# A change to a kernel

A Trainium2 kernel in raw Bass. Each change is traced through the code before it is run; then its result is given, and at the end why.

## The inputs

From the reference program:

~~~python
D_MODEL = 1024
BATCH = 1
SEQ = 256
DEPTH = 1
D_MIX = D_MODEL
HEAD_DIM = 64
SB_HEADS = 8
SB_WIDTH = SB_HEADS * HEAD_DIM
SG_HEADS = 8
SG_WIDTH = SG_HEADS * HEAD_DIM
D_IN = 3 * SB_WIDTH + 2 * SG_WIDTH
CHUNK = 128
Q_BLOCK = 128
N_GROUPS = 4
EXPERTS_PER_GROUP = 8
TOP_K = 2
D_EXPERT = 512
EPS = 1e-6
DA_HEADS = 4
DA_DIM = 64
NSA_HEADS = 8
NSA_GROUPS = 2
NSA_DIM = 64
NSA_CMP_BLOCK = 32
NSA_SEL_BLOCK = 64
NSA_TOPN = 16
NSA_WINDOW = 512
NSA_CMP_HIDDEN = 256
MEM_LEN = 256
CA_HEADS = 4
CA_DIM = 128
PEER_HEADS = 8
PEER_NKEYS = 128
PEER_EXPERTS = PEER_NKEYS * PEER_NKEYS
PEER_DKEY = 256
PEER_TOPK = 16
PEER_CHUNK = 128
DA_QK = DA_HEADS * 2 * DA_DIM
DA_V = DA_HEADS * 2 * DA_DIM
NSA_Q = NSA_HEADS * NSA_DIM
NSA_KV = 6 * NSA_GROUPS * NSA_DIM
NSA_G = NSA_HEADS * 3
IN_SIZES = (DA_QK, DA_QK, DA_V, NSA_Q, NSA_KV, NSA_G, D_MODEL, D_MODEL)
IN_TOTAL = DA_QK * 2 + DA_V + NSA_Q + NSA_KV + NSA_G + 2 * D_MODEL
_drawn_inputs = setup_inputs
def setup_inputs(seed=0):
    out = dict(first_inputs(seed))
    for name, value in second_inputs(seed + 1).items():
        if name != "x":
            out[name + "_2"] = value
    return out
def setup_inputs(seed=0):
    import zlib
    import numpy as np
    out = dict(_drawn_inputs(seed))
    spreads = {}
    factors = {'sg_norm_g': 4.612,
     'b_spatial': 3.265,
     'sb_out_norm_g': 3.105,
     'sg_out_norm_g': 3.976,
     'ffn_norm_g': 2.678,
     'b_router_group': 4.22,
     'b_router_expert': 4.327,
     'norm_mix_2': 4.17,
     'diff_subln_2': 5.756,
     'nsa_cmp_pos_2': 3.514,
     'nsa_ck_w1_2': 2.689,
     'nsa_ck_w2_2': 2.679,
     'norm_cross_2': 8.0,
     'norm_mem_2': 8.0,
     'norm_ffn_2': 45.961,
     'norm_final_2': 8.027}
    for name, (base, spread) in spreads.items():
        noise = np.random.default_rng([zlib.crc32(name.encode()), seed]).standard_normal(out[name].shape)
        drawn = base * np.exp(spread * noise) if base else spread * noise
        out[name] = __import__('jax').numpy.asarray(drawn.astype(out[name].dtype))
    for name, factor in factors.items():
        out[name] = (out[name] * factor).astype(out[name].dtype)
    return out
~~~

## The kernel

This version passes the check below. Parts that the changes do not touch are left out, as marked.

~~~python
from contextlib import ExitStack
import concourse.bass as bass
from concourse import mybir
F32 = mybir.dt.float32
F32R = mybir.dt.float32r
U32 = mybir.dt.uint32
ALU = mybir.AluOpType
ACT = mybir.ActivationFunctionType
AX = mybir.AxisListType.X
EPS = 1e-6
SLOTS = 64
D = 1024
# ... lines 13 to 27 left out
    def at(self, name):
        return self.sem, self.value[name]
# ... lines 30 to 37 left out
    def at(self):
        return self.sem, self.count
class Bump:
    def __init__(self, t, lo, hi):
        self.t, self.at, self.hi = t, lo, hi
# ... lines 43 to 49 left out
def program(nc, x, const, small, rows, w_in, w_sp, w_out, w_r, w_gate, w_up, w_down, mem, w_in2, ck1, ck2,
            w_a, w_b, w_out2, w_cq, w_ckv, w_co, w_pq, subk, uv, gp, fin2, out):
    with ExitStack() as ctx:
# ... lines 53 to 74 left out
        PSt = ctx.enter_context(nc.psum_tensor("PS", [128, 8 * 512], F32))
# ... lines 76 to 105 left out
        LO.append(None)
        LO.append(None)
        LO.append(None)
        LO.append(None)
        LO.append(rounded("LOW", "Wk", 5120, 4096))
        LO.append(None)
# ... lines 112 to 121 left out
        for ex in range(32):
# ... lines 123 to 125 left out
        for name, src, slot, half in (
                ("b0", w_in2[0], 0, 0), ("b1", w_in2[1], 1, 1), ("b2", w_in2[2], 2, 0), ("b3", w_in2[3], 3, 1), ("b4", w_in2[4], 0, 0),
                ("b5", w_in2[5], 1, 1), ("b6", w_in2[6], 2, 0), ("b7", w_in2[7], 3, 1), ("ck0", ck1[0], 9, None), ("ck1", ck1[1], 0, None),
                ("b8", w_in2[8], 0, 0), ("b9", w_in2[9], 1, 1), ("wa", rows4(w_a), 2, 2),
                ("wb", rows4(w_b), 3, 3), ("kv0", w_ckv[0], 0, 0), ("kv1", w_ckv[1], 1, 1), ("o21", w_out2[1], 7, None),
                ("cq", w_cq[0], 0, None), ("co", rows4(w_co), 4, None), ("o20", w_out2[0], 1, None), ("pq0", w_pq[0], 5, None),
                ("pq1", w_pq[1], 3, None), ("pq2", w_pq[2], 9, None), ("pq3", w_pq[3], 0, None)):
            piece(name, src, slot, half)
        load_order = list(loads)
        def arrived(name):
            return loads[name][3]
        def raw(name):
            s = loads[name][1]
            return AR[:, s * 4096:s * 4096 + 4096] if s < 6 else (Wk[:, 4800:8896], XN[:, :], Wk[:, 5120:9216], EX8[:, :])[s - 6]
        def load_piece(sp, name, behind=2):
            i = load_order.index(name)
            if i >= behind:
                sp.wait_ge(*arrived(load_order[i - behind]))
            src, dst = loads[name][0], raw(name)
            to = dst.rearrange("p (a n) -> p a n", a=src.shape[1]) if len(src.shape) == 3 else dst
            sp.dma_start(to, src).then_inc(*(arrived(name)[0], 16))
        def high_quarters(act, name, steps, quarters=range(4), landed=None):
            act.wait_ge(*(landed or arrived(name)))
            w, hi = raw(name), HI[loads[name][2]][:, :]
            for k in quarters:
                cs = slice(1024 * k, 1024 * k + 1024)
                act.activation(hi[:, cs], w[:, cs], ACT.Copy).then_inc(*steps.up(f"{name}.{k}"))
        def low_quarters(eng, name, highs, steps, quarters=range(4)):
            w, hi, lo = raw(name), HI[loads[name][2]][:, :], LO[loads[name][1]][:, :]
            for k in quarters:
                cs = slice(1024 * k, 1024 * k + 1024)
                eng.wait_ge(*highs.at(f"{name}.{k}"))
                eng.tensor_tensor(lo[:, cs], w[:, cs], hi[:, cs].bitcast(F32), ALU.subtract).then_inc(*steps.up(f"{name}.{k}"))
        def mm(pe, o, l, r, start, stop):
            return pe.matmul(o, l, r, start=start, stop=stop, skip_group_check=True)
        wm_set = sem("wm_set")
        def spare(pe, b, n):
            for _ in range(n):
                mm(pe, P(b)[:, 0:256], WMt[:, 0:128], WMt[:, :], True, True)
        def tr(pe, o, i, n=128):
            return pe.transpose(o, i, ident[0:n, 0:n])
        def three(pe, o, lh, ll, rh, rl, first, last):
            mm(pe, o, lh, rh, first, False)
            mm(pe, o, lh, rl, False, False)
            return mm(pe, o, ll, rh, False, last)
        def halves_of(name):
            return (v[:, :].rearrange("p (c n) -> p c n", c=8) for v in (HI[loads[name][2]], LO[loads[name][1]]))
        def turned(pe, name, X, o, m, lows=None, xlows=None, tag=None):
            wh, wl = halves_of(name)
            ms = slice(m * 128, m * 128 + 128)
            for c in range(8):
                if lows and c % 2 == 0:
                    pe.wait_ge(*lows.at(f"{name}.{c // 2}"))
                if xlows and c % 2 == 0:
                    pe.wait_ge(*xlows.at(f"{tag}{c + 1}"))
                t = three(pe, o, wh[:, c, ms], wl[:, c, ms], X[0][:, c, :], X[1][:, c, :], c == 0, c == 7)
            return t
        def turned_pair(pe, name, X, lows, xlows, tag, steps, bank):
            wh, wl = halves_of(name)
# ... lines 185 to 190 stand in the diff
                    t = three(pe, P(bank + m)[:, 0:256], wh[:, c, ms], wl[:, c, ms], X[0][:, c, :], X[1][:, c, :], c == 0, c == 7)
                    if c == 7:
                        t.then_inc(*steps.up(f"q{m}"))
        def out_part_pe(pe, j, tt, cs):
            wh, wl = halves_of(f"out{j}")
            xs = slice(tt * 128, tt * 128 + 128)
            for c in cs:
                t = three(pe, P(4 + 2 * j + tt), X2[0][:, c, xs], X2[1][:, c, xs], wh[:, c, :], wl[:, c, :], c == 4, c == 3)
            return t
        def tokens(pe, name, X, o, tt, lows=None, xlows=None, tag=None, ncol=512):
            wh, wl = halves_of(name)
            xs = slice(tt * 128, tt * 128 + 128)
            for c in range(8):
                if lows and c % 2 == 0:
                    pe.wait_ge(*lows.at(f"{name}.{c // 2}"))
                if xlows and c % 2 == 0:
                    pe.wait_ge(*xlows.at(f"{tag}{c + 1}"))
                t = three(pe, o, X[0][:, c, xs], X[1][:, c, xs], wh[:, c, 0:ncol], wl[:, c, 0:ncol], c == 0, c == 7)
            return t
        def matvec(pe, o, lhs, rhs, n):
            for c in range(n):
                t = mm(pe, o, lhs(c), rhs(c), c == 0, c == n - 1)
            return t
        def turn_pe(pe, src, steps, name):
            for c in range(8):
                for tt in range(2):
                    o = P(c // 2)[:, (c % 2) * 256 + tt * 128:(c % 2) * 256 + tt * 128 + 128]
                    t = tr(pe, o, src[:, tt, c::8])
                if c % 2:
                    t.then_inc(*steps.up(f"{name}.{c // 2}"))
        def chunk(c):
            return P(c // 2)[:, (c % 2) * 256:(c % 2) * 256 + 256]
        def turn_act(act, X, gain, steps, tag, turned, name, cs=range(8)):
            for c in cs:
                if c % 2 == 0:
                    act.wait_ge(*turned.at(f"{name}.{c // 2}"))
                act.activation(X[0][:, c, :], chunk(c), ACT.Copy, scale=1.0 if gain is None else gain[:, c:c + 1]).then_inc(
# ... lines 228 to 234 stand in the diff
        def mean(dve, ss, width):
            return dve.tensor_scalar(ss, ss, 1.0 / width, EPS, ALU.mult, ALU.add)
        def square_sum(act, src, junk, ss):
            return act.activation(junk, src, ACT.Square, accum_out=ss)
        def square_sum_dve(dve, src, junk, ss):
            return dve.tensor_tensor_reduce(junk, src, src, 1.0, 0.0, ALU.mult, ALU.add, ss)
        def scaled(dve, o, i, s):
            return dve.tensor_scalar(o, i, s, None, ALU.mult)
        rms = Steps(sem("rms"), ["half", "x", "vg", "mixg", "mixb", "ffn", "end1", "o", "mem", "c0", "s0", "c1", "s1", "end2a", "end2b"])
        HALF = ST[:, 32:40]
        def rstd_pool(pool, mean_at, site, a, b):
            pool.wait_ge(*mean_at)
            pool.wait_ge(*rms.at("half"))
            pool.tensor_tensor(ST[:, a:b], ST[:, a:b], HALF[:, 0:b - a], ALU.pow).then_inc(*rms.up(site))
        own, a_own = Own(sem("dve_own")), Own(sem("act_own"))
        eights = lambda tag: [f"{tag}{c}" for c in range(8)]
        fours = lambda tag: [f"{tag}{m}" for m in range(4)]
        twos = lambda tag: [f"{tag}{t}" for t in range(2)]
        ld_in0 = sem("ld_in0")
        ld_x, ld_id, ld_sm, ld_co, ld_rw, ld_wr, ld_ws = (sem(f"ld_{n}") for n in ("x", "id", "sm", "co", "rw", "wr", "ws"))
        gated, broken = [f"m{c}" for c in range(4, 8)], fours("m")
        a_pe = Steps(sem("a_pe"), [*split_steps("turn"), *fours("q"), *fours("k"), "z0", "z1", "z2", *twos("g"), *twos("u"),
                                   "sum0", "sum1", "sum2", "space", *twos("v"), "turn2.2", "turn2.3", "pv", "turn2.0", "turn2.1",
                                   "r00", "r01", "r10", "r11"])
        a_act = Steps(sem("a_act"), ["sq", "xs0", "in0.0", *eights("x"), "in0.1", "in0.2", "in0.3", *split_steps("in1"), *fours("q"),
                                     *split_steps("in4"), *fours("k"), *split_steps("in3"), "abs", "exp", "ln0", "ln1", "ln2",
                                     *twos("g"), "sqv", *split_steps("in2"), *twos("u"), *split_steps("out0"), "e0", "e1", "e2", "sqg",
                                     *twos("v"), *gated, *split_steps("out1"), "sqb", *broken])
        a_dve = Steps(sem("a_dve"), ["ss", "mean", "xs1", "in0.0", *eights("x"), "in0.1", "in0.2", "in0.3", *split_steps("in1"),
                                     *split_steps("in4"),
                                     *split_steps("in3"), "gain", "sp0", "sp0m", "sp1", "sp2", "sp2m", "meanv", "vg", *split_steps("in2"),
                                     "min0", "min2", "mx0", "mx1", "mx0u", "mx1u", *split_steps("out0"), "meang", "msg", *gated,
                                     *split_steps("out1"), "meanb", "msb", *broken, "r00", "r01", "r10", "r11"])
        a_pool = Steps(sem("a_pool"), ["ws"])
        wk = Bump(Wk, 0, 9200)
        w2 = Bump(AR, 6 * 4096, 8 * 4096)
        aq, ak = (wk(1024, "p (m t) -> p m t", m=4) for _ in range(2))
        AV = wk(1024, "p (t n) -> p t n", t=2)
        WS = wk(1024, "p (h t) -> p h t", h=8)
        MX = wk(2048, "p (t n) -> p t n", t=2)
        U1 = wk(1024, "p (t n) -> p t n", t=2)
        SPL = w2(3072)
        T1 = w2(3072)
        VG = w2(1024, "p (t n) -> p t n", t=2)
        blocks = [(0, 0), (0, 1), (1, 1)]
        def mixers_sp(sp):
            sp.dma_start(H, x.rearrange("(t p) d -> p t d", p=128)).then_inc(ld_x, 16)
            sp.dma_start(CO[:, 0:128], const[:, 0:128]).then_inc(ld_id, 16)
            sp.dma_start(SM[:, :], small).then_inc(ld_sm, 16)
            sp.dma_start(raw("in0")[:, 0:1024], w_in[0][:, 0:1024]).then_inc(ld_in0, 16)
            sp.dma_start(raw("in0")[:, 1024:], w_in[0][:, 1024:]).then_inc(arrived("in0")[0], 16)
            for name in ("in1", "in4"):
                load_piece(sp, name)
            sp.dma_start(CO[:, 128:], const[:, 128:CO_WIDTH]).then_inc(ld_co, 16)
            sp.dma_start(WS, w_sp.rearrange("p (h t) -> p h t", h=8)).then_inc(ld_ws, 16)
            load_piece(sp, "in3")
            sp.dma_start(RW[:, 0:1536], rows).then_inc(ld_rw, 16)
            sp.dma_start(WR, w_r.rearrange("p (c n) -> p c n", c=8)).then_inc(ld_wr, 16)
            load_piece(sp, "eg0", len(load_order))
# ... lines 294 to 299 left out
        def mixers_pe(pe):
            pe.wait_ge(wm_set, 1)
            spare(pe, 6, 8)
            pe.wait_ge(*a_dve.at("mean"))
            spare(pe, 6, 8)
# ... lines 305 to 308 left out
            spare(pe, 6, 6)
# ... lines 310 to 475 left out
                    dve.tensor_tensor(v, v, bc(co["m01"].unsqueeze(1), [128, 8, 128]), ALU.mult).then_inc(*a_dve.up(f"sp{b}m"))
            dve.wait_ge(*a_act.at("sqv"))
            mean(dve, ST[:, 4:6], 512).then_inc(*a_dve.up("meanv"))
            dve.wait_ge(*rms.at("vg"))
            dve.wait_ge(ld_rw, 16)
            for tt in range(2):
                t = dve.scalar_tensor_tensor(VG[:, tt, :], VG[:, tt, :], ST[:, 4 + tt:5 + tt], rw["sg"], ALU.mult, ALU.mult)
            t.then_inc(*a_dve.up("vg"))
            low_quarters(dve, "in2", a_act, a_dve)
            for b in (0, 2):
                v, zv = (t.rearrange("p (h t) -> p h t", h=8) for t in (T1[:, b * 1024:(b + 1) * 1024], P(2 * b, 2)))
                dve.wait_ge(*a_pe.at(f"sum{b}"))
                dve.tensor_tensor(v, zv, bc(co["neg"].unsqueeze(1), [128, 8, 128]), ALU.min).then_inc(*a_dve.up(f"min{b}"))
            dve.wait_ge(*a_pe.at("space"))
            gate_rows = [MX[:, c, 512:].rearrange("p (h d) -> p h d", h=8) for c in range(2)]
            for c in range(2):
                o = P(0, 2).rearrange("p (h c d) -> p h c d", h=8, c=2)[:, :, c, :]
                dve.tensor_tensor(gate_rows[c], o, bc(sm["bsp"].unsqueeze(2), [128, 8, 64]), ALU.add).then_inc(*a_dve.up(f"mx{c}"))
            dve.wait_ge(*a_act.at("u1"))
            for c in range(2):
                u = U1[:, c, :].rearrange("p (h d) -> p h d", h=8)
                dve.wait_ge(*a_dve.at(f"mx{c}"))
                dve.tensor_tensor(gate_rows[c], gate_rows[c], u, ALU.mult).then_inc(*a_dve.up(f"mx{c}u"))
            low_quarters(dve, "out0", a_act, a_dve)
            dve.wait_ge(*a_act.at("sqg"))
            mean(dve, ST[:, 10:12], 512).then_inc(*a_dve.up("meang"))
            dve.wait_ge(*rms.at("mixg"))
            for tt in range(2):
                t = scaled(dve, MX[:, tt, 512:1024], MX[:, tt, 512:1024], ST[:, 10 + tt:11 + tt])
            t.then_inc(*a_dve.up("msg"))
            turn_dve(dve, X2, sm["g_mix"], a_act, a_dve, "m", range(4, 8))
            low_quarters(dve, "out1", a_act, a_dve)
            dve.wait_ge(*a_act.at("sqb"))
            mean(dve, ST[:, 8:10], 512).then_inc(*a_dve.up("meanb"))
            dve.wait_ge(*rms.at("mixb"))
            for tt in range(2):
                t = scaled(dve, MX[:, tt, 0:512], P(tt), ST[:, 8 + tt:9 + tt])
            t.then_inc(*a_dve.up("msb"))
            turn_dve(dve, X2, sm["g_mix"], a_act, a_dve, "m", range(4))
            for j in range(2):
                for tt in range(2):
                    h = H[:, tt, j * 512:(j + 1) * 512]
                    dve.wait_ge(*a_pe.at(f"r{j}{tt}"))
                    dve.tensor_tensor(h, P(4 + 2 * j + tt), h, ALU.add).then_inc(*a_dve.up(f"r{j}{tt}"))
        def mixers_pool(pool):
            pool.memset(HALF, -0.5).then_inc(*rms.up("half"))
            rstd_pool(pool, a_dve.at("mean"), "x", 0, 2)
            pool.wait_ge(ld_ws, 16)
            pool.wait_ge(ld_co, 16)
            pool.tensor_tensor(WS, WS, bc(co["tri"].unsqueeze(1), [128, 8, 128]), ALU.mult).then_inc(*a_pool.up("ws"))
            rstd_pool(pool, a_dve.at("meanv"), "vg", 4, 6)
            rstd_pool(pool, a_dve.at("meang"), "mixg", 10, 12)
            rstd_pool(pool, a_dve.at("meanb"), "mixb", 8, 10)
        route = ["max0", "max1", "gidx0", "gidx1", "gidxf", "ghot", "masked", "picked", "emax0", "emax1", "eidx0", "eidx1", "eidxf",
                 "hot", "hots", "chosen", "far", "gneg", "eneg"]
        shares = ["gone", "eone", "share0", "share1", "weighed", "ws", "gates"]
        m_pe_names = [*twos("early"), *twos("late"), *twos("logit"), "rank", "count", *fours("gather0.")]
        m_act_names = ["sq00", "sq01", *twos("ne"), "sq10", "nl0", "sq11", "nl1", *twos("xh"), *twos("gexp"), *twos("eexp"),
                       "x0.2", "x0.3", "x0.4", "x0.5"]
        m_dve_names = ["none", "nl0", "mean", "nl1", "group0", "expert0", "group1", "max0", "expert1", *route[1:],
# ... lines 536 to 547 stand in the diff
        f_pe, f_act, f_dve = sem("f_pe"), sem("f_act"), sem("f_dve")
        f_ld = [sem(f"f_ld{i}") for i in range(3)]
        wk = Bump(Wk, 0, 4800)
        w2 = Bump(AR, 6 * 4096, 8 * 4096)
        XGH = rounded("XGH", "AR", 6 * 4096 + 6144, 2048)
        halves = tuple(v[:, :].rearrange("p (t d) -> p t d", t=2) for v in (XGH, XHt))
        NE = [RW[:, 256 * c if c < 2 else 1024 + 256 * c:][:, 0:256] for c in range(4)]
        SQ = [AR[:, at:at + 512] for at in range(7 * 4096 + 2048, 8 * 4096, 512)]
        LG = wk(72, "p (t n) -> p t n", t=2)
        G8 = wk(16, "p (t n) -> p t n", t=2)
        E8 = wk(16, "p (t n) -> p t n", t=2)
        M8 = wk(32, "p (a t n) -> p a t n", a=2, t=2)
        XF = wk(32, "p (a t n) -> p a t n", a=2, t=2)
        OG = wk(8, "p (t n) -> p t n", t=2)
        OE = wk(32, "p (a t n) -> p a t n", a=2, t=2)
        EX = wk(64, "p (t n) -> p t n", t=2)
        CB = wk(64, "p (t n) -> p t n", t=2)
        SL = wk(64, "p (t n) -> p t n", t=2)
        sc = wk(16, "p (k t) -> p k t", t=2)
        RK = wk(64, "p (t n) -> p t n", t=2)
        CR = wk(64, "p (t n) -> p t n", t=2)
        rkf, crf, slf = (v.rearrange("p t n -> p (t n)") for v in (RK, CR, SL))
        XG = w2(4096, "p (b c n) -> p b c n", b=2, c=8)
        PG = rounded("PG", "Wk", wk.at, 2048)[:, :].rearrange("p (b t e d s) -> p b t e d s", b=2, t=2, e=4, d=2)
        wk(2048)
        twice = lambda v: v.rearrange("p d s -> p (d s)")
        HP = wk(512, "p (b n) -> p b n", b=2)
        PT2 = rounded("PT2", "Wk", wk.at, 512)[:, :].rearrange("p (b n) -> p b n", b=2)
        wk(512)
        YH = rounded("YH", "Wk", wk.at, 1024)[:, :].rearrange("p (b n) -> p b n", b=2)
        wk(1024)
        SLOT_GATE = wk(2)
        SG = w2(512, "p (b n) -> p b n", b=2)
        HM = w2(512, "p (b n) -> p b n", b=2)
        YL = rounded("YL", "AR", w2.at, 1024)[:, :].rearrange("p (b n) -> p b n", b=2)
        io = co["iota"]
        FIRST_ROWS = {0: m_dve, 2: m_act, 3: m_act, 4: m_act, 5: m_act, 6: m_dve}
        def experts_sp(sp):
            for ex in range(2, 32):
                for k, name in enumerate((f"eg{ex}", f"eu{ex}", f"ed{ex}")):
                    j = 3 * ex + k - 8
                    if j >= 0:
                        sp.wait_ge(*m_pe.at(f"{('gate', 'up', 'y')[j % 3]}{j // 3}"))
                        load_piece(sp, name, 3)
            sp.wait_ge(*m_pe.at("y29"))
            sp.wait_ge(*arrived("eg31"))
            for k in range(4):
                cs = slice(1024 * k, 1024 * k + 1024)
                sp.dma_start(raw("b0")[:, cs], w_in2[0][:, cs]).then_inc(b0_quarter[k], 16)
            sp.wait_ge(*m_pe.at("gate30"))
            load_piece(sp, "b1")
        DECIDED_AT = 20
        def high_of_first_unit(act, k):
            high_quarters(act, "b0", b_act, range(k, k + 1), (b0_quarter[k], 16) if k < 3 else arrived("b0"))
        def gather_pe(pe, g, s):
            b = g % 2
            o = P(7).rearrange("p (c n) -> p c n", c=2)
            for k in range(2):
                for n in range(4):
                    tt = n // 2
# ... lines 608 to 630 left out
        def experts_pe(pe):
# ... lines 632 to 634 left out
            pe.wait_ge(ld_wr, 16)
            logits_pe(pe, 0, range(4))
            pe.wait_ge(*a_dve.at("r11"))
            rows_turned_pe(pe, 1, 1).then_inc(*m_pe.up("late1"))
            logits_pe(pe, 1, range(4))
            for tt in range(2):
                pe.wait_ge(*m_act.at(f"nl{tt}"))
                pe.wait_ge(*m_dve.at(f"nl{tt}"))
                logits_pe(pe, tt, range(4, 8)).then_inc(*m_pe.up(f"logit{tt}"))
            spare(pe, 6, 26)
            pe.wait_ge(*m_dve.at("chosen"))
            mm(pe, P(0)[:, 0:32], co["m01"], SL[:, 0, :], True, True)
            mm(pe, P(0)[:, 32:64], co["one"], SL[:, 0, :], True, False)
            mm(pe, P(0)[:, 32:64], co["m01"], SL[:, 1, :], False, True).then_inc(*m_pe.up("rank"))
            mm(pe, P(1)[:, 0:32], co["one"], SL[:, 0, :], True, False)
            mm(pe, P(1)[:, 0:32], co["one"], SL[:, 1, :], False, True).then_inc(*m_pe.up("count"))
            spare(pe, 3, 14)
            for tt in range(2):
                pe.wait_ge(*m_act.at(f"xh{tt}"))
                pe.wait_ge(*m_dve.at(f"pg0.{tt}"))
                for s in range(4):
                    first_gather_pe(pe, s, tt, 0)
            for tt in range(2):
                pe.wait_ge(*m_dve.at(f"xl{tt}"))
                for s in range(4):
                    t = first_gather_pe(pe, s, tt, 1)
                    if tt:
                        t.then_inc(*m_pe.up(f"gather0.{s}"))
            def add(ex):
                b = ex % 2
                if ex == 0:
                    pe.wait_ge(*m_dve.at("flag"))
                pe.wait_ge(*m_dve.at(f"ys{ex}"))
                for tt in range(2):
                    for j in range(2):
                        r = slice(64 * j, 64 * j + 64)
                        to = PT2[r, b, tt * 128:tt * 128 + 128]
                        mm(pe, P(2 * tt + j), to, YH[r, b, :], ex == 0, False)
                        t = mm(pe, P(2 * tt + j), to, YL[r, b, :], False, ex == 31)
                t.then_inc(*m_pe.up(f"add{ex}"))
            def gate_of_slots(ex):
                g, k4 = ex // 4, ex % 4
                pe.wait_ge(*m_dve.at(f"hr{ex - 1}" if ex else "gates"))
                for tt in range(2):
                    t = mm(pe, P(5 - ex % 2)[:, 0:1], twice(PG[:, g % 2, tt, k4]).bitcast(F32), CB[:, tt, ex:ex + 1], tt == 0, tt == 1)
                t.then_inc(*m_pe.up(f"gsum{ex}"))
            def expert(ex):
                g, k4, b = ex // 4, ex % 4, ex % 2
                G = P(4 + b)
                wg, wu = (raw(f"{n}{ex}").rearrange("p (c n) -> p c n", c=8) for n in ("eg", "eu"))
                wd = raw(f"ed{ex}").rearrange("p (h c n) -> p h c n", h=2, c=2)
                xg = XG[:, g % 2, :, k4 * 64:k4 * 64 + 64]
                if k4 == 0 and g:
                    pe.wait_ge(*m_dve.at(f"x{g}.7"))
                for w, z, name, step in ((wg, 0, f"eg{ex}", f"gate{ex}"), (wu, 256, f"eu{ex}", f"up{ex}")):
                    pe.wait_ge(*arrived(name))
                    for c in range(8):
                        if ex == 0 and z == 0 and c in FIRST_ROWS:
                            pe.wait_ge(*FIRST_ROWS[c].at(f"x0.{c}"))
# ... lines 694 to 700 stand in the diff
                    mm(pe, P(k), ident, H[:, k // 2, 512 * (k % 2):512 * (k % 2) + 512], False, False)
                if ex < 31:
                    gate_of_slots(ex)
                pe.wait_ge(*m_dve.at(f"h{ex}"))
                for c in range(2):
                    tr(pe, G[:, c * 128:c * 128 + 128], HM[:, b, c::2])
                for tt in range(2):
                    t = mm(pe, G[:, 256 + tt * 128:384 + tt * 128], twice(PG[:, g % 2, tt, k4]), WMt[:, 0:128], True, True)
# ... lines 709 to 714 stand in the diff
                        if g:
                            pe.wait_ge(*m_dve.at(f"x{g}.7"))
                    else:
                        pe.wait_ge(*m_dve.at(f"x{g + 1}.{2 * k4 - 1}"))
                    gather_pe(pe, g + 1, k4)
                ht = HP[:, b, :].rearrange("p (c h s) -> p h c s", c=2, h=2)
                pe.wait_ge(*m_act.at(f"hp{ex}"))
                pe.wait_ge(*m_dve.at(f"gs{ex}"))
                pe.wait_ge(*arrived(f"ed{ex}"))
                pe.wait_ge(*m_dve.at(f"ys{ex - 1}" if ex else "x0.6"))
                for c in range(4):
                    for j in range(2):
                        t = mm(pe, P(6)[64 * j:64 * j + 64, :], ht[:, c // 2, c % 2, :], wd[:, c // 2, c % 2, 512 * j:512 * j + 512],
                               c == 0, c == 3)
                t.then_inc(*m_pe.up(f"y{ex}"))
# ... lines 730 to 737 stand in the diff
            with overflowed(pe):
                last_experts()
                rest_pe(pe)
            m_pe.count = done
            with pe.Else():
                last_experts()
        def experts_act(act):
            def squares(j, tt):
                act.wait_ge(*a_dve.at(f"r{j}{tt}"))
                act.activation(SQ[2 * j + tt], H[:, tt, 512 * j:512 * j + 512], ACT.Square, scale=1.0 / 32,
                               accum_out=ST[:, 48 + 2 * j + tt:49 + 2 * j + tt]).then_inc(*m_act.up(f"sq{j}{tt}"))
            def rows(j, tt, name, step, ks):
                act.wait_ge(*m_pe.at(f"{step}{tt}"))
                for k in ks:
                    c = 4 * j + k
                    t = act.activation(feature_rows(c)[:, tt * 128:tt * 128 + 128], turned_rows(j, tt, k), ACT.Copy,
                                       scale=sm["g_ffc"][:, c:c + 1])
                t.then_inc(*m_act.up(f"{name}{tt}"))
            squares(0, 0)
            squares(0, 1)
            for tt in range(2):
                rows(0, tt, "ne", "early", range(4))
            for tt in range(2):
                squares(1, tt)
                rows(1, tt, "nl", "late", (2, 3))
            act.wait_ge(*rms.at("ffn"))
            for tt in range(2):
                act.activation(halves[0][:, tt, :].rearrange("p (c n) -> p c n", c=8), H[:, tt, :].rearrange("p (n c) -> p c n", c=8),
                               ACT.Copy, scale=ST[:, tt:tt + 1]).then_inc(*m_act.up(f"xh{tt}"))
            act.wait_ge(*m_dve.at("eneg"))
            for tt in range(2):
                act.activation(G8[:, tt, 0:4], G8[:, tt, 0:4], ACT.Exp, bias=sc[:, 0, tt:tt + 1],
                               accum_out=sc[:, 1, tt:tt + 1]).then_inc(*m_act.up(f"gexp{tt}"))
            for tt in range(2):
                act.activation(M8[:, 0, tt, 0:2], M8[:, 1, tt, 0:2], ACT.Exp, bias=sc[:, 3, tt:tt + 1],
                               accum_out=sc[:, 4, tt:tt + 1]).then_inc(*m_act.up(f"eexp{tt}"))
            for c in range(2, 6):
                act.wait_ge(*m_pe.at(f"gather0.{c // 2}"))
                act.activation(XG[:, 0, c, :], P(4 + c // 2)[:, (c % 2) * 256:(c % 2) * 256 + 256], ACT.Copy,
                               scale=sm["g_ffn"][:, c:c + 1]).then_inc(*m_act.up(f"x0.{c}"))
            for ex in range(32):
                b, G = ex % 2, P(4 + ex % 2)
                act.wait_ge(*m_pe.at(f"up{ex}"))
                act.activation(SG[:, b, :], G[:, 0:256], ACT.Silu).then_inc(*m_act.up(f"silu{ex}"))
                act.wait_ge(*m_pe.at(f"turned{ex}"))
                act.activation(HP[:, b, :], G[:, 0:256], ACT.Copy).then_inc(*m_act.up(f"hp{ex}"))
                if ex == 31:
                    for k in range(3):
                        high_of_first_unit(act, k)
                act.wait_ge(*m_pe.at(f"y{ex}"))
                act.activation(YH[:, b, :], P(6), ACT.Copy, scale=SLOT_GATE[:, b:b + 1]).then_inc(*m_act.up(f"ysh{ex}"))
            high_of_first_unit(act, 3)
            act.wait_ge(*m_pe.at("add31"))
            for tt in range(2):
                act.activation(H[:, tt, 512:1024], P(2 * tt + 1), ACT.Copy).then_inc(*m_act.up(f"r{tt}1"))
        def logits_dve(dve, tt):
            dve.wait_ge(*m_pe.at(f"logit{tt}"))
            for o, lo, hi, name in ((G8[:, tt, 0:4], 0, 4, "group"), (LG[:, tt, 4:36], 4, 36, "expert")):
                dve.scalar_tensor_tensor(o, P(4 + tt)[:, lo:hi], ST[:, tt:tt + 1], sm["rb"][:, lo:hi], ALU.mult, ALU.add).then_inc(
# ... lines 797 to 870 left out
        def experts_dve(dve):
# ... lines 872 to 913 left out
            for ex in range(32):
# ... lines 915 to 919 left out
                dve.wait_ge(*m_pe.at(f"gsum{ex}"))
# ... lines 921 to 931 left out
            dve.wait_ge(*m_pe.at("add31"))
# ... lines 933 to 945 left out
        def rest_sp(sp):
            with overflowed(sp):
                sp.wait_ge(*m_pe.at("add31"))
# ... lines 949 to 1066 left out
        for n in range(27):
# ... lines 1068 to 1071 left out
            if n < 24 and n % 2 == 0:
                for i in (n, n + 1):
                    b_pe_names.append(f"score{i}")
                    b_dve_names += [f"dist{i}", f"mx{i}.0", f"mx{i}.1"]
                    b_act_names.append(f"soft{i}")
            if unit_done(n)[0]:
                b_pe_names.append(unit_done(n)[0])
            if unit_done(n)[1] == "g":
                b_act_names.append(unit_done(n)[0])
            if m is not None:
                b_pe_names.append(f"turn{m}")
                b_act_names.append(f"pt{m}")
# ... lines 1084 to 1096 left out
            if unit_done(n)[1] in ("k", "v"):
                b_act_names.append(unit_done(n)[0])
# ... lines 1099 to 1129 left out
        VC = w2(128, p=8)
        BDV = w2(512, p=64)
        SC = w2(128, "p (t h c) -> p t h c", t=2, h=8)
        CS = w2(64, "p (k t h) -> p k t h", k=4, t=2)
        PCT = w2(256, p=64)
        w2(120)
        SGA = w2(2048, "p (t n) -> p t n", t=2)
        SGB = w2(2048, "p (t n) -> p t n", t=2)
        scf = SC.rearrange("p t h c -> p (t h) c")
        csf = [CS[:, k, :, :].rearrange("p t h -> p (t h)") for k in range(4)]
        tiles = ((0, slice(0, 128)), (1, slice(128, 384)))
        MM = RW[:, :].rearrange("p (t d) -> p t d", t=2)
        MX2 = tuple(rounded(n, "AR", at, 2048)[:, :].rearrange("p (c t) -> p c t", c=8)
                    for n, at in (("MH", 6 * 4096), ("ML", 6 * 4096 + 2048)))
        junk = AR[:, 6 * 4096 + 1024:6 * 4096 + 3072].rearrange("p (t d) -> p t d", t=2)
        ld_mem, ld_bd = sem("ld_mem"), sem("ld_bd")
        def mixers2_sp(sp):
            for name, step in (("b2", m_pe.at("up30")), ("b3", m_pe.at("y30"))):
                sp.wait_ge(*step)
                load_piece(sp, name)
            sp.wait_ge(*m_dve.at("g1"))
            sp.dma_start(MM, mem.rearrange("(t p) d -> p t d", p=128)).then_inc(ld_mem, 16)
            sp.dma_start(co["bd"], const[:, CO_WIDTH:]).then_inc(ld_bd, 16)
            load_piece(sp, "ck0", len(load_order))
            for name, step in (("b4", b_pe.at("q3")), ("b5", b_pe.at("k3")),
                               ("b6", b_pe.at("va1")), ("b7", b_pe.at("qb3")), ("ck1", b_pe.at("kv3")), ("b9", b_pe.at("vb1")),
                               ("b8", b_pe.at("cmp")), ("wa", b_pe.at("g01")), ("wb", b_pe.at("g11")),
                               ("kv0", b_pe.at("g21")), ("kv1", b_pe.at("g31")), ("o21", b_pe.at("g31")),
                               ("cq", b_pe.at("mk3")), ("co", b_pe.at("mk3")), ("o20", b_pe.at("mv1")), ("pq0", b_pe.at("mv1"))):
                sp.wait_ge(*step)
                load_piece(sp, name)
        def head_of(n):
            return n % 2 * 4 + n % 8 // 2
        def score_of(n):
            if n < 8:
                return slice(64 * (n % 2), 64 * (n % 2) + 64), bq, bk, n // 2, n // 2, float(2.0 ** (-2.0 * (n // 2 + 1)))
            j, h = (n - 8) // 8, head_of(n)
            return slice(64 * (h // 4), 64 * (h // 4) + 64), qB, kV, h % 4, 2 + j, float(2.0 ** -(h + 1.0))
        def turn_bank(m):
            return 2
        def key_bank(k):
            return (3, 5, 4, 5)[k]
        def memory_chunk(c):
            return P(4 + c % 4 // 2)[:, (c % 2) * 256:(c % 2) * 256 + 256]
        DIAG = XZ[:, 0, 0:256].rearrange("p (t n) -> p t n", t=2)
        WIDE = CO[:, 640:896]
        def copied(tag, m):
            return f"kv{m}.e" if tag == "kv" else f"{tag}{m}"
        def mixers2_pe(pe):
            def row_turned(tt, c):
                return tr(pe, chunk(c)[:, tt * 128:tt * 128 + 128], H[:, tt, c::8])
            pe.wait_ge(*m_dve.at("r00"))
            pe.wait_ge(*m_act.at("r01"))
            for c in range(4):
                row_turned(0, c)
            pe.wait_ge(*m_dve.at("r10"))
            pe.wait_ge(*m_act.at("r11"))
            for c in range(8):
                if c >= 4:
                    row_turned(0, c)
# ... lines 1190 to 1195 stand in the diff
            for tt in range(2):
                pe.wait_ge(*b_dve.at(f"diag{tt}"))
                t = mm(pe, P(0)[:, tt * 128:tt * 128 + 128], co["one"], DIAG[:, tt, :], True, True)
            t.then_inc(*b_pe.up("wide"))
            for m in range(4):
                if m >= 2:
                    pe.wait_ge(*b_dve.at(f"k{m - 2}"))
                turned(pe, "b1", X2, P(2 + m % 2)[:, 0:256], m, *((b_dve,) if m == 0 else ())).then_inc(*b_pe.up(f"k{m}"))
            for tt in range(2):
                pe.wait_ge(*b_dve.at(f"q{2 + tt}"))
                tokens(pe, "b2", X2, P(4 + tt), tt, *((b_dve,) if tt == 0 else ())).then_inc(*b_pe.up(f"va{tt}"))
            for name, tag, bank, before in (("b3", "qb", 0, "q"), ("b4", "kv", 2, "k")):
                for m in range(4):
                    pe.wait_ge(*b_dve.at(copied(tag, m - 2) if m >= 2 else f"{before}{m + 2}"))
                    if tag == "qb" and m == 0:
                        pe.wait_ge(*b_dve.at("wide"))
                    turned(pe, name, X2, P(bank + m % 2)[:, 0:256], m, *((b_dve,) if m == 0 else ())).then_inc(*b_pe.up(f"{tag}{m}"))
            for tt in range(2):
                tokens(pe, "b5", X2, P(6 + tt)[:, 0:280], tt, *((b_dve,) if tt == 0 else ()), ncol=280).then_inc(*b_pe.up(f"vb{tt}"))
            pe.wait_ge(*b_dve.at("kv3.e"))
            def piece_pe(i):
                if i in (1, 2):
                    if i == 1:
                        pe.wait_ge(*b_act.at("vb1"))
                        pe.wait_ge(*b_dve.at("tk"))
                        pe.wait_ge(*b_pool.at("kp"))
                    pe.wait_ge(*arrived(f"ck{i - 1}"))
                    w = raw(f"ck{i - 1}").rearrange("p (l n) -> p l n", l=16)
                    for l in range(16 * i - 16, 16 * i):
                        q = slice(32 * (l % 4), 32 * (l % 4) + 32)
                        for b in range(2):
                            r = slice(64 * b, 64 * b + 64)
                            t = mm(pe, P(6 + b)[q, 0:256], KP[r, :, l], w[r, l % 16, :], l < 4, l >= 28)
                elif i == 3:
                    pe.wait_ge(*b_act.at("he0"))
                    pe.wait_ge(*b_dve.at("he1"))
                    for b in range(2):
                        for ht in range(2):
                            t = mm(pe, P(6)[:, b * 32 + ht * 16:b * 32 + ht * 16 + 16], HE[:, b, ht * 128:ht * 128 + 128], co["sel"],
                                   True, True)
                elif i == 5:
                    pe.wait_ge(*b_act.at("hid"))
                    pe.wait_ge(ld_c2, 16)
                    for g in range(2):
                        r = slice(64 * g, 64 * g + 64)
                        for ht in range(2):
                            mm(pe, P(6)[r, 0:8], CK2[:, 0, ht, :], HID[:, 0, ht, g * 8:g * 8 + 8], ht == 0, ht == 1)
                        for ht in range(2):
                            t = mm(pe, P(7)[0:8, g * 64:g * 64 + 64], HID[:, 1, ht, g * 8:g * 8 + 8], CK2[:, 1, ht, :], ht == 0, ht == 1)
                elif i == 7:
                    pe.wait_ge(*b_act.at("vc"))
                    vcb = bc(VC.rearrange("p (g d) -> p g d", g=2).unsqueeze(1), [8, 4, 2, 64])
                    t = mm(pe, P(6)[0:64, :].rearrange("p (r g d) -> p r g d", r=4, g=2), co["esel"][0:8, :], vcb, True, True)
                elif i == 9:
                    pe.wait_ge(*b_dve.at("bd"))
                    for tt in range(2):
                        for h in range(8):
                            r = slice(64 * (h // 4), 64 * (h // 4) + 64)
                            t = mm(pe, P(6 + h // 4)[:, tt * 32 + h % 4 * 8:tt * 32 + h % 4 * 8 + 8],
                                   qB[r, h % 4, tt * 128:tt * 128 + 128], KCT[r, :], True, True)
# ... lines 1256 to 1675 left out
        S = AR[:, 6 * 4096:7 * 4096].rearrange("p (a n) -> p a n", a=32)
# ... lines 1677 to 1717 left out
        def heads_pe(pe, name, tt, bank, ms, cs=range(8)):
# ... lines 1719 to 1745 left out
        def branch_pe(pe, v, tt, j, bank, cs=range(4)):
# ... lines 1747 to 1948 left out
        for g in range(256):
            if g == LENT_FROM:
                assert len(RING) == LENT_PLACE
                free = [len(RING)] + free
                RING.append(LENT)
# ... lines 1954 to 1960 left out
            place_of.append(free.pop(0))
            free.append(place_of[g])
        g_in = [sem(f"g_in{k}") for k in range(17)]
        uses, earlier, last = [], [], {}
        for g, k in enumerate(place_of):
            uses.append(place_of[:g + 1].count(k))
            earlier.append(last.get(k))
# ... lines 1968 to 2061 left out
        def peer_pe(pe):
            pe.wait_ge(*l_dve.at("id64"))
            chain_pe(pe, CHAIN_PE[-1])
            for b in range(len(SIZES)):
# ... lines 2066 to 2070 left out
                if len(SIZES) - 8 <= b < len(SIZES) - 3:
                    spare(pe, 7, 8)
# ... lines 2073 to 2536 left out
~~~

## The check

Each version is built for the chip and then run in the instruction-level simulator with its race detector on. The run must end, and the outputs must be finite and agree with the reference within bounds. A version can fail by a data race, a semaphore race, a deadlock, NaN or inf, wrong values, a read of memory that it has not written, or a refusal by the build. The simulator fills memory that was never written with NaN and refuses most reads of bytes that still belong to an earlier tile.

## Change 1, to the kernel above

~~~diff
--- before.py
+++ after.py
@@ -185,6 +185,9 @@
             for c in range(8):
                 if c % 2 == 0:
                     pe.wait_ge(*lows[c // 2].at(f"{name}.{c // 2}"))
+                if c < 2:
+                    pe.wait_ge(*xlows.at(f"{tag}{c}"))
+                elif c % 2 == 0:
                     pe.wait_ge(*xlows.at(f"{tag}{c + 1}"))
                 for m in range(2):
                     ms = slice(m * 128, m * 128 + 128)
@@ -228,7 +231,9 @@
                     *steps.up(f"{tag}{c}"))
         def turn_dve(dve, X, gain, highs, steps, tag, cs=range(8)):
             for c in cs:
-                if c % 2 == 0:
+                if c < 2:
+                    dve.wait_ge(*highs.at(f"{tag}{c}"))
+                elif c % 2 == 0:
                     dve.wait_ge(*highs.at(f"{tag}{c + 1}"))
                 dve.scalar_tensor_tensor(X[1][:, c, :], chunk(c), 1.0 if gain is None else gain[:, c:c + 1],
                                          X[0][:, c, :].bitcast(F32), ALU.mult, ALU.subtract).then_inc(*steps.up(f"{tag}{c}"))
@@ -536,12 +541,12 @@
                        "xl0", "rank0", "pg0.0", "pg0.1", "xl1", *shares, "x0.0", "x0.6", "rest0", *twos("rest1"), "most", "flag"]
         for ex in range(32):
             g, k4 = ex // 4, ex % 4
-            m_pe_names += [f"gate{ex}", f"up{ex}", *([f"add{ex - 1}"] if 0 < ex < 31 else []), *([f"gsum{ex}"] if ex < 31 else []),
+            m_pe_names += [f"gate{ex}", f"up{ex}", *([f"add{ex - 1}"] if ex else []), *([f"gsum{ex}"] if ex < 31 else []),
                            f"turned{ex}", *([f"gather{g + 1}.{k4}"] if g < 7 else []), *(["gsum31"] if ex == 31 else []), f"y{ex}"]
             m_act_names += [f"silu{ex}", f"hp{ex}", f"ysh{ex}"]
             m_dve_names += [*([f"pg{g + 1}.0", f"pg{g + 1}.1"] if k4 == 0 and g < 7 else []), f"h{ex}", f"gs{ex}", f"hr{ex}",
                             *([f"x{g + 1}.{2 * k4}", f"x{g + 1}.{2 * k4 + 1}"] if g < 7 else []), f"ys{ex}"]
-        m_pe_names += ["add30", "add31"]
+        m_pe_names.append("add31")
         m_act_names += ["r01", "r11", "sqh0", "sqh1", "sqg0", "sqg1"]
         m_dve_names += ["r00", "r10", "g0", "g1", "mean1", "mean2"]
         m_pe, m_act, m_dve = Steps(sem("m_pe"), m_pe_names), Steps(sem("m_act"), m_act_names), Steps(sem("m_dve"), m_dve_names)
@@ -694,7 +699,7 @@
                         for j in range(2):
                             t = mm(pe, G[64 * j:64 * j + 64, z:z + 256], xg[:, c, :], w[:, c, 256 * j:256 * j + 256], c == 0, c == 7)
                     t.then_inc(*m_pe.up(step))
-                if 0 < ex < 31:
+                if ex:
                     add(ex - 1)
                 if ex in ROWS_KEPT_AT:
                     k = ROWS_KEPT_AT.index(ex)
@@ -709,6 +714,7 @@
                 t.then_inc(*m_pe.up(f"turned{ex}"))
                 if ex == 31:
                     gate_of_slots(ex)
+                    spare(pe, 7, 3)
                 if g < 7:
                     if k4 == 0:
                         pe.wait_ge(*m_dve.at(f"pg{g + 1}.1"))
@@ -730,8 +736,9 @@
             def last_experts():
                 for ex in range(DECIDED_AT, 32):
                     expert(ex)
-                add(30)
+                spare(pe, 7, 11)
                 add(31)
+                spare(pe, 7, 8)
             for ex in range(DECIDED_AT):
                 expert(ex)
             done = m_pe.count
@@ -1190,6 +1197,7 @@
                 t = row_turned(1, c)
                 if c % 2:
                     t.then_inc(*b_pe.up(f"turn.{c // 2}"))
+            spare(pe, 5, 7)
             turned_pair(pe, "b0", X2, [b_dve] * 4, b_dve, "x", b_pe, 6)
             for m in (2, 3):
                 turned(pe, "b0", X2, P(2 + m)[:, 0:256], m).then_inc(*b_pe.up(f"q{m}"))
~~~

### Trace

1. Hunks in the diff's order.
- `turned_pair`: PE waits `x0` at c=0 and `x1` at c=1; even c from 2 on still waits `x{c+1}`.
- `turn_dve`: DVE waits the high step `{tag}0` for c=0 and `{tag}1` for c=1, instead of `{tag}1` once. It reads `chunk(c)` in PSUM and `X[0]`, and writes `X[1]`.
- `m_pe_names`: `add30` moves from the tail into expert 31's list; only `add31` stays at the tail.
- `expert`: `if 0 < ex < 31` becomes `if ex`, so `add(30)` runs inside expert 31 on banks 0 to 3.
- `expert`, ex 31: `spare(pe, 7, 3)` after `gate_of_slots(31)`, bank 7.
- `last_experts`: `add(30)` is dropped, 11 spares go in before `add(31)` and 8 after, all on bank 7.
- `mixers2_pe`: `spare(pe, 5, 7)` before `turned_pair`, bank 5.

2. `turned_pair`, operand order. At c=0 PE waits `lows[0].at("b0.0")` and x0; at c=1, x1; at c=2, `b0.1` and x3, which covers chunks 2 and 3; at c=6, x7. Is the high half `X[0][:, c, :]` also ready? The DVE low step for c is incremented only after DVE has waited for ACT's step c, so x0 on the DVE semaphore implies ACT's x0. Chunk 1 follows through x1 in the same way. The operands are therefore ordered.

3. `turn_dve`, data order. For c=0, `dve.wait_ge(*highs.at("x0"))` follows ACT's write of `X[0][:, 0, :]`. For c=1 the wait is x1. The PSUM source was written before ACT's `turned.at(f"{name}.{c // 2}")` wait was met, because PE increments only after both chunks of the pair. The bytes read are all written, so there is no unwritten read here.

4. `turn_dve`, banks. `chunk(c)` is `P(c // 2)[:, (c % 2) * 256:(c % 2) * 256 + 256]`. Chunk 0 is bank 0 columns 0 to 255, and chunk 1 is bank 0 columns 256 to 511. ACT's queue in `turn_act` is: wait turned.0, read chunk 0 (increments x0), read chunk 1 (increments x1), wait turned.1, read chunk 2. The ACT instruction for c=1 has no wait between it and c=0, so it starts as soon as x0 is done. DVE is released by x0 and reads chunk 0, bank 0. Can the two overlap? DVE reads bank 0, all 128 partitions, while ACT reads bank 0, all 128 partitions, at other columns. Nothing orders ACT's x1 against DVE's c=0 instruction.

5. Does a read against a read matter? The Trainium skill's PSUM page says any two of the three engines on one bank × quadrant at once collide, with ScalarE read against VectorE read included and disjoint columns no protection. It adds that colliding reads mostly return wrong data. The old wait, `{tag}{c + 1}` at even c, held DVE until ACT had finished both chunks of the bank and moved to the next one. At c=2 the retained wait is x3: ACT is then in bank 2 while DVE reads bank 1, which is clean. At c=6 the wait is x7 and ACT has finished. Only bank 0 lost its separation.

6. Does some other wait close it? DVE could arrive late. In the second mixer, DVE must pass its own earlier work, and those lines are left out. In the first mixer `a_dve` lists `in0.0` before `x0`, and `a_act` also lists `in0.0` before its x0. DVE's low quarter of in0.0 waits for ACT's in0.0, then overlaps ACT's x0. Nothing printed makes DVE wait for x1. `turn_dve(..., range(4))` for tag "m" is also affected: ACT m0 releases DVE's m0 read of bank 0 beside ACT's m1. Before it, DVE has only `msb`, which ACT's turn must itself follow through PE's `turn2.0`, so DVE is idle and waiting there. The overlap is then the expected schedule. For `range(4, 8)` the c=4 wait is m5, unchanged.

7. Does the surrounding code treat banks as exclusive? The first gather gives ACT chunks 2 to 5 (banks 5 and 6), while DVE's two steps x0.0 and x0.6 match banks 4 and 7. `he0` on ACT and `he1` on DVE match PE's results in separate banks 6 and 7. This suggests bank-level ownership, though the detector's treatment of read pairs is not printed.

8. `m_pe` order. Expert 31 increments gate31, up31, add30, turned31, gsum31, y31, then add31. The list gives exactly gate31, up31, `add30`, turned31, gsum31, y31, and then the appended add31. For ex=1 the list and code give add0 after up1; ex=0 gives no add in either. The order agrees.

9. `add(30)` in expert 31: can it wait for ever? It waits ys30. That needs y30, which PE issued at the end of expert 30, and ysh30, which ACT issues before silu31. No printed dependency needs a later PE step. It reads `PT2[r, 0]` and `YH[r, 0]`; expert 31 writes slot b=1. Banks 0 to 3 hold open sums, with start only at ex=0, and stop stays at ex=31.

10. Spares on bank 7. The last gather is for group 7, in experts 24 to 27, and expert 28 waits `x7.7`, after DVE's last read of it. Experts 28 to 31 do not gather. `start=True` clears the written-bits of bank 7 only, so the sums in banks 0 to 3 survive. `WMt` is still an operand of the `turned31` matmuls and of later spares in `peer_pe`.

11. Spare on bank 5. Expert 31's G is bank 5. Its ACT copy was awaited as hp31; the DVE steps h31, gs31 and hr31 precede ys31 in `m_dve`, and `add(31)` waits ys31. In the overflow branch, PE's waits on r10 and r11 stand before the spare; `rest_pe` itself is left out. Next, `va1` starts bank 5 afresh on PE. No fault is found there.

12. Weighing. The name list, the moved add and the spares hold. The exposed place is bank 0 in `turn_dve`: ACT reads chunk 1 while DVE, released by step 0, reads chunk 0 of the same bank, with no line ordering them. It is met first in the first mixer's x turn and again at m0. The forecast is a PSUM bank conflict; the remaining doubt is whether the detector reports two reads.

Verdict before the run: it fails with a data race (chance of passing: 30 in 100).

### Result

The version failed with a data race.

~~~text
PsumBankConflict: PSUM bank conflict (core 0): DVE READ(PS) and the earlier Activation READ(PS) both use PSUM bank 0, partitions 0-31, and nothing orders them: the earlier instruction is Activation instruction #5 and engine DVE is only synchronized with Activation instructions through #4.
Prior Instruction I-10159 : ACT Activation out=[dt.float32r@XH_57_set+256:[[2048, 128], [1, 256]]] in=[dt.float32@PS_set+256:[[4096, 128], [1, 256]], 0, dt.float32@SM_set+9:[[405, 128], [1, 1]], 0] func=ActivationFunctionType.Copy  update:S[a_act]++1
Current Instruction I-12732 : DVE TensorScalarPtr wait:S[a_act]>=4 out=[dt.float32r@XL_58_set:[[2048, 128], [1, 256]]] in=[dt.float32@PS_set:[[4096, 128], [1, 256]], dt.float32@SM_set+8:[[405, 128], [1, 1]], dt.float32@XH_57_set:[[2048, 128], [1, 256]]] op0=AluOpType.mult reverse0=False op1=AluOpType.subtract reverse1=False apply_transpose=False is_tensor_scalar_addr=False is_scalar_tensor_tensor=True is_tensor_tensor_scan=False negate_second_output=False  update:S[a_dve]++1
~~~

## Trying a fix

Step 4 found it: DVE waits `S[a_act]>=4`, x0, and reads `PS_set`; Activation instruction #5, x1, reads `PS_set+256`, also bank 0. Synchronization stops at #4. The `c < 2` wait in `turn_dve` must again cover x1, which also mends m0.

~~~diff
--- before.py
+++ after.py
@@ -232,7 +232,5 @@
         def turn_dve(dve, X, gain, highs, steps, tag, cs=range(8)):
             for c in cs:
-                if c < 2:
-                    dve.wait_ge(*highs.at(f"{tag}{c}"))
-                elif c % 2 == 0:
+                if c % 2 == 0:
                     dve.wait_ge(*highs.at(f"{tag}{c + 1}"))
                 dve.scalar_tensor_tensor(X[1][:, c, :], chunk(c), 1.0 if gain is None else gain[:, c:c + 1],
~~~

DVE now enters each bank only after ACT has read both of its chunks, for every tag and range. PE keeps its separate waits for low steps 0 and 1, which still imply the high steps. No count or space changes. The remaining risk is a fault hidden behind this early stop, in the moved `add(30)` or in the spares on banks 5 and 7, where `rest_pe` is left out; the printed waits make that unlikely. Chance of passing: 88 in 100.

The patched version passed the check.

The pass confirms that the restored pair wait orders DVE behind both ACT reads of bank 0; the patched version was not run on a chip. It cures the fault by taking back the whole `turn_dve` hunk, and gives up only the overlap of DVE's chunk 0 with ACT's chunk 1. The split waits in `turned_pair`, the moved `add(30)` and the spares stay, though no run tested any of them alone. The printed code shows no other place to mend.

## Why change 1 failed

The deciding rule is that two engines must not use one PSUM bank and quadrant unordered, reads included. The message states it for this pair, and the Trainium skill's PSUM page for the chip, where overlapping reads raise the collision error and mostly return wrong data. Before the change, the wait for the odd chunk's step at each even c protected these lines. A chip would be harmed whenever the reads overlap.

The trace in hindsight. The forecast was right. Step 4 decided it, and step 5 added that read against read counts. Step 11 has a false detail: the next use of bank 5 after the spare is not `va1` but `q3`, since `turned(pe, "b0", X2, P(2 + m)[:, 0:256], m)` takes `P(5)` at m=3. It also starts its sum afresh on PE, so the step's conclusion stands. The result settles the doubt in steps 7 and 12 about whether the detector reports two reads. Step 6 rests partly on left-out lines, since the first mixer's calls of `turn_act`, and of `turn_dve` for the x turn, are not printed; the message confirms that site. The failing run stopped before it could show the repeat at m0. Step 9's view of what ys30 needs and step 10's view of DVE's last read of bank 7 also rest on left-out lines. The patched version keeps the split waits in `turned_pair`, the moved `add(30)` and the spares, and its pass fits steps 2 and 8 to 10 and the conclusion of step 11.

To carry over. When a wait is split from a pair of chunks to each chunk, check whether the pair shares a PSUM bank and quadrant that another engine may still be reading or writing; data readiness of the one chunk does not order the bank.
